# A change to a kernel

A Trainium2 kernel in raw Bass. Each change is traced through the code before it is run; then its result is given, and at the end why.

## The inputs

From the reference program:

~~~python
D_MODEL = 2048
BATCH = 1
SEQ = 256
DEPTH = 2
EPS = 1e-6
M_WIDTH = D_MODEL // 4
M_HEAD_DIM = 128
M_HEADS = M_WIDTH // M_HEAD_DIM
M_CHUNK = 128
M_CONV = 4
S_WIDTH = D_MODEL // 4
S_GROUP = 16
S_GROUPS = S_WIDTH // S_GROUP
S_STATE = 64
S_DT_MIN = 0.001
S_DT_MAX = 0.1
N_WIDTH = D_MODEL - M_WIDTH - S_WIDTH
N_HEAD_DIM = 128
N_HEADS = N_WIDTH // N_HEAD_DIM
N_KV_HEADS = N_HEADS // 4
CMP_BLOCK = 32
CMP_STRIDE = 16
CMP_HIDDEN = N_HEAD_DIM
SLC_BLOCK = 64
SLC_TOPK = 16
WINDOW = 512
Q_BLOCK = 128
ROPE_THETA = 10000.0
NEG_INF = -1e30
FORCED_SCORE = 1e9
D_FF = ((8 * D_MODEL // 3 + 127) // 128) * 128
FFN_CONV = 3
PROJ_SIZES = (2 * M_WIDTH, M_WIDTH, M_WIDTH, M_HEADS, M_HEADS, S_WIDTH, N_WIDTH, 6 * N_KV_HEADS * N_HEAD_DIM, 3 * N_HEADS)
D_PROJ = 4 * M_WIDTH + 2 * M_HEADS + S_WIDTH + N_WIDTH + 6 * N_KV_HEADS * N_HEAD_DIM + 3 * N_HEADS
kernel_name = "hybrid_mlstm_s5_nsa_trunk"
~~~

The reference program's inputs, by name, type and shape:

~~~text
x: float32 [1, 256, 2048]
c: float32 [1, 2048]
positions: int32 [1, 256]
w_ada: float32 [2, 2048, 12288]
b_ada: float32 [2, 12288]
g_pre_mix: float32 [2, 2048]
g_post_mix: float32 [2, 2048]
g_pre_ffn: float32 [2, 2048]
g_post_ffn: float32 [2, 2048]
w_in: float32 [2, 2048, 5152]
w_out: float32 [2, 2048, 2048]
m_conv_w: float32 [2, 4, 1024]
m_conv_b: float32 [2, 1024]
m_i_bias: float32 [2, 4]
m_f_bias: float32 [2, 4]
m_norm_g: float32 [2, 4, 128]
s_lam_re: float32 [2, 32, 64]
s_lam_im: float32 [2, 32, 64]
s_log_dt: float32 [2, 32]
s_b_re: float32 [2, 32, 64, 16]
s_b_im: float32 [2, 32, 64, 16]
s_c_re: float32 [2, 32, 16, 64]
s_c_im: float32 [2, 32, 16, 64]
s_d: float32 [2, 512]
s_w_glu: float32 [2, 512, 512]
s_b_glu: float32 [2, 512]
n_cmp_pos: float32 [2, 2, 32, 128]
n_cmp_w1: float32 [2, 2, 4096, 128]
n_cmp_w2: float32 [2, 2, 128, 128]
f_w_up: float32 [2, 2048, 11008]
f_conv_w: float32 [2, 3, 5504]
f_conv_b: float32 [2, 5504]
f_w_down: float32 [2, 5504, 2048]
~~~

## The kernel

This version passes the check below. Parts that the changes do not touch are left out, as marked.

~~~python
import numpy as np
import concourse.bass as bass
from concourse import mybir
from concourse.alu_op_type import AluOpType as ALU
from contextlib import ExitStack
F32 = mybir.dt.float32
F32R = mybir.dt.float32r
I32 = mybir.dt.int32
ACT = mybir.ActivationFunctionType
AX = mybir.AxisListType
P = 128
D, SEQ, DEPTH = 2048, 256, 2
EPS = 1e-6
KT = D // P
TT = SEQ // P
# ... lines 16 to 20 left out
SQ = ST // UT
SC = 2 * S_GROUP
SL = 4
# ... lines 24 to 29 left out
DFF = ((8 * D // 3 + 127) // 128) * 128
FT = DFF // P
# ... lines 32 to 40 left out
CH = KT * P // 2
KH = KT // 2
RING = 5
SPLIT = 4
# ... lines 45 to 49 left out
C_CMP = 82
N_CMP = 8
C_OUT = C_CMP + N_CMP
C_UP = C_OUT + 2 * KT
C_DOWN = C_UP + 4 * FT
CHUNKS = C_DOWN + 2 * FT
BODY = 20
S_OUT = C_CMP
S_UP = S_OUT + 2 * KT
S_DOWN = S_UP + 4 * FT
NS = S_DOWN + 2 * FT
# ... lines 61 to 63 left out
NXS = 2 * KT + FT
FREE = 5
T_O, T_U, T_Q, T_KV, T_QK, T_V = 0, 4, 8, 16, 28, 36
# ... lines 67 to 74 left out
K_OUT = (*range(8, KT), *range(4, 8), *range(4))
# ... lines 76 to 80 left out
def _ring_places():
    split, raw, at = [], [], 0
# ... lines 83 to 100 left out
UC = 1024
UNITS = 6 * D // UC
UG = UC // P
UCH = KT
# ... lines 105 to 128 left out
def trunk(nc, x, c_cols, pos, consts, aux_d, ada_d, ada_b, glu_d, stream, out):
    with ExitStack() as ctx:
        def sb(name, shape, dt=F32):
            return ctx.enter_context(nc.sbuf_tensor(name, shape, dt))
        xs = sb("xs", [P, TT, D])
        at_xs = nc.sbuf_base - TT * D * 4
        side = nc.alloc_sbuf_tensor_at("side", [P, TT * D], F32, offset=at_xs, align_bytes=32)
        scratch = sb("scratch", [P, 2 * KT * SEQ])
        at = nc.sbuf_base - 2 * KT * SEQ * 4
        hT = nc.alloc_sbuf_tensor_at("hT", [P, KT, 2, SEQ], F32R, offset=at, align_bytes=32)
        hT_hi, hT_lo = hT[:, :, 0, :], hT[:, :, 1, :]
        mix = sb("mix", [P, NMIX, SEQ])
        ring = sb("ring", [P, RING, CH])
        w_hi = sb("w_hi", [P, SPLIT, CH], F32R)
        at_hi = nc.sbuf_base - SPLIT * CH * 4
        w_lo = sb("w_lo", [P, SPLIT, CH], F32R)
        at_lo = nc.sbuf_base - SPLIT * CH * 4
        x_hi = sb("x_hi", [P, 2, SEQ], F32R)
# ... lines 147 to 149 left out
        x_lo = sb("x_lo", [P, 2, SEQ], F32R)
        ff_u = nc.alloc_sbuf_tensor_at("ff_u", [P, 2, SEQ], F32, offset=nc.sbuf_base - 2 * SEQ * 4, align_bytes=32)
        sg24 = nc.alloc_sbuf_tensor_at("sg24", [3 * NH, SEQ], F32, offset=nc.sbuf_base - 2 * SEQ * 4, align_bytes=32)
        ada_w = sb("ada_w", [P, ASLOT, UC])
        ada_acc = sb("ada_acc", [P, 2, UC])
        aux = sb("aux", [P, A_W])
        cst = sb("cst", [P, K_W])
        rope_c = sb("rope_c", [P, SEQ])
        rope_s = sb("rope_s", [P, SEQ])
        mod = sb("mod", [P, 3, KT])
        mod2 = sb("mod2", [P, 3, KT])
        modA = sb("modA", [P, KT])
        gg = sb("gg", [P, KT])
# ... lines 163 to 169 stand in the diff
        d_out = nc.dram_tensor("s5_out_w", (DEPTH, 2, 2, P, SH * P), F32).ap()
        d_own = nc.dram_tensor("s5_own_w", (DEPTH, 2, P, SH * P), F32).ap()
        gates_t = sb("gates_t", [P, TT, 3 * NH])
        gt_d = nc.dram_tensor("gate_rows", (DEPTH, 2, D), F32).ap()
        x_d = nc.dram_tensor("x_kept", (P, TT, D), F32).ap()
        rcol = sb("rcol", [4, 4])
        bcol = sb("bcol", [P, 4, MH])
        att_s = sb("att_s", [P, 2, 16])
        ps = ctx.enter_context(nc.psum_tensor("ps", [P, 8, 512], F32))
        def A(name, a=None, b=None, p=P):
            o, w = A_OFF[name]
            return aux[0:p, o + (a or 0):o + (w if b is None else b)]
        def K(name, a=None, b=None, p=P):
            o, w = K_OFF[name]
            return cst[0:p, o + (a or 0):o + (w if b is None else b)]
        ident, ones = K("ident"), K("ones")
        class Signal:
            def __init__(self, name, per_layer=None):
                self.sem = ctx.enter_context(nc.semaphore(name))
                self.per_layer = per_layer
                self.given = 0
            def by(self, ins, n=1):
                self.given += n
                ins.then_inc(self.sem, n)
                return ins
            def wait(self, eng, l, k):
                eng.wait_ge(self.sem, l * self.per_layer + k)
            def chain(self, eng, l, ins):
                self.by(ins)
                eng.wait_ge(self.sem, self.given)
# ... lines 200 to 206 left out
        w_used = sem("w_used")
# ... lines 208 to 210 left out
        xhi_ready, xlo_ready = sem("xhi_ready"), sem("xlo_ready")
# ... lines 212 to 218 left out
        rms_act = Signal("rms_act", 8)
        rstd = Signal("rstd", 8)
        dve = Signal("dve", DVE_STEPS)
        act = Signal("act", ACT_STEPS)
        x_ready = Signal("x_ready", 4)
        xn_ready = Signal("xn_ready", 4 * XN_PARTS)
        h_tr = Signal("h_tr", 16)
        modA_ready = Signal("modA_ready", 2)
        h_hi = Signal("h_hi", 2 * KT)
# ... lines 228 to 233 stand in the diff
        qk_cv = Signal("qk_cv", 8)
        gate_ev = Signal("gate_ev", 2)
        s5_pd, s5_pa = Signal("s5_pd", 3), Signal("s5_pa", 4)
# ... lines 237 to 264 left out
        m_num, m_inv, m_h, m_ss, m_rs, m_out = (Signal(n, 2) for n in ("m_num", "m_inv", "m_h", "m_ss", "m_rs", "m_out"))
        m_sig, m_qib_ready = Signal("m_sig", 1), Signal("m_qib_ready", 1)
        m_tr = Signal("m_tr", 2)
        ff_tap, ff_conv, ff_gelu, ff_mul = sem("ff_tap"), sem("ff_conv"), sem("ff_gelu"), sem("ff_mul")
        ff_side, ff_sum = sem("ff_side"), sem("ff_sum")
# ... lines 270 to 273 left out
        gt_row = mix[:, W_S5 + 4:W_S5 + 12, :].rearrange("p a b -> p (a b)")
# ... lines 275 to 284 left out
        SP5 = lambda i: s5p[:, i, :]
        xn = mix[:, 0:KT, :].rearrange("p a b -> p (a b)").rearrange("p (t d) -> p t d", t=TT)
        o_gated = mix[:, KT:2 * KT, :].rearrange("p a b -> p (a b)").rearrange("p (t d) -> p t d", t=TT)
# ... lines 288 to 293 stand in the diff
            return (mod2, mod)[n % 2]
        def mod_col(u):
            u = u % UNITS
            m, at = (mod2, (u - 4) * UG) if 4 <= u < 10 else (mod, (u + 2) % UNITS * UG)
            return m[:, :, :].rearrange("p a b -> p (a b)")[:, at:at + UG]
        def mtile(t):
            return mix[:, t, :] if isinstance(t, int) else mix[:, bass.ds(t, 1), :].rearrange("p a b -> p (a b)")
        psf = ps[:, :, :].rearrange("p a b -> p (a b)")
# ... lines 302 to 322 left out
        M_DEN = 16
# ... lines 324 to 328 left out
        def _(sp):
# ... lines 330 to 336 left out
            def load(l, at, src):
                s = at % RING
                before = [q for q in RING_USED if q < at and q % RING == s]
                if at >= RING_OUT + RING:
                    sp.wait_ge(raw_free, l * NS + S_OUT + at - RING_OUT - RING + 1)
                elif before:
# ... lines 343 to 345 left out
                    else:
                        sp.wait_ge(raw_free, l * NS + RING_SPLIT.index(q) + 1)
                elif l:
                    sp.wait_ge(raw_free, l * NS - RING + s + 1)
                else:
                    sp.wait_ge(ada_step, max(n for n in range(HEAD_UNITS * UCH) if n % HEAD_SLOTS == s) + 1)
                to = ring[:, s, :]
                if at in RING_RAW[R_GLU:]:
                    to = to.rearrange("p (k n) -> p k n", k=4)
                sp.dma_start(to, src).then_inc(ring_full[s], 16)
# ... lines 356 to 369 left out
            for l in range(DEPTH):
# ... lines 371 to 388 left out
                with sp.Fori(7, CYCLES) as cyc:
                    for s in range(RING):
                        at = sp.snap(cyc * RING + (l * CHUNKS + C_OUT + s))
                        sp.wait_ge(raw_free, cyc * RING + (l * NS + S_OUT + s - RING + 1))
# ... lines 393 to 400 left out
        def _(pool):
            def wait(sem_, value):
                value = value if isinstance(value, int) else pool.to_reg(value)
                pool.wait_ge(c_in, 16)
                pool.wait_ge(sem_, value)
            def bias(u, a, red):
# ... lines 407 to 430 left out
            for l in range(DEPTH):
# ... lines 432 to 480 left out
                if l < DEPTH - 1:
                    wait(w_used, l * NS + S_DOWN + 1)
                    pool.dma_start(aux[:, :], aux_d[l + 1, :, :]).then_inc(aux_in, 16)
        @block.tensor
        def _(pe):
# ... lines 486 to 489 left out
            def reduce_unit(u, a, free, bank=7, col=0):
# ... lines 491 to 493 left out
                for k in range(UG):
                    m = pe.matmul(ps[:, bank, col + k:col + k + 1], ada_acc[:, a, k * P:(k + 1) * P], ones[:, 0:1], start=True, stop=True)
# ... lines 496 to 506 left out
            def first_proj(l):
                for half in range(2):
                    for b in range(4 * half, 4 * half + 4):
                        for n in range(2):
                            if b == 4 * half:
                                split_ready(l * NS + (2 + half if n else half))
                            if n or b == 0:
                                h_lo.wait(pe, l, min(b + n + 1, 8))
                            for k in (2 * b, 2 * b + 1):
                                ks = slice(k % KH * P, (k % KH + 1) * P)
                                for p, (w, h) in enumerate(((w_hi, hT_hi), (w_hi, hT_lo), (w_lo, hT_hi))):
                                    m = pe.matmul(ps[:, n, 0:SEQ], w[:, 2 * n + half, ks], h[:, k, :],
                                                  start=k == 0 and p == 0, stop=k == KT - 1 and p == 2)
                            if b % 4 == 3 and n == 0:
                                m.then_inc(w_used, 1)
                m.then_inc(w_used, 2)
            def proj(l, c, bank):
                for half in range(2):
                    split_ready(l * NS + c + half)
                    s = (c + half) % SPLIT
                    for kk in range(KH):
                        k = half * KH + kk
                        ks = slice(kk * P, (kk + 1) * P)
                        for p, (w, h) in enumerate(((w_hi, hT_hi), (w_hi, hT_lo), (w_lo, hT_hi))):
# ... lines 531 to 541 stand in the diff
                        for p, (xx, w) in enumerate(((x_hi, w_hi), (x_hi, w_lo), (x_lo, w_hi))):
# ... lines 543 to 549 stand in the diff
                    for j in range(2):
                        if t == 0:
                            pe.wait_ge(xlo_ready, x0 + j + 1)
                        for half in range(2):
                            if t == 0:
                                split_ready(n + 2 * j + half)
# ... lines 556 to 562 stand in the diff
                    if t == 0:
                        first_done.by(m)
            pe.wait_ge(cst_in, 16)
            for u in range(4):
                reduce_unit(u, u % 2, u)
            for l in range(DEPTH):
# ... lines 569 to 755 left out
                for n, t in enumerate(ORDER):
# ... lines 757 to 793 left out
                    if n == MB_TILE:
                        glu_z.wait(pe, l, 4)
                        mg_d.wait(pe, l, 2)
                        for ck in range(2):
                            pe.transpose(ps[:, 7, 4 * ck:4 * ck + 4], rows(3, ck * P, (ck + 1) * P), K("ident", 0, 4, 4))
                        m_row.wait(pe, l, 1)
                        for ck in range(2):
                            m = pe.transpose(ps[:, 7, 8 + 4 * ck:12 + 4 * ck], rows(0, ck * P, (ck + 1) * P), K("ident", 0, 4, 4))
# ... lines 802 to 819 left out
                def piece(j):
                    half = j // KT
                    c = S_OUT + j
                    pe.wait_ge(xlo_ready, l * NXS + j + 1)
                    split_ready(l * NS + c)
                    for t in range(TT):
                        ts_ = slice(t * P, (t + 1) * P)
                        for p, (xx, w) in enumerate(((x_hi, w_hi), (x_hi, w_lo), (x_lo, w_hi))):
                            for b in range(2):
                                m = pe.matmul(ps[:, 4 * t + 2 * half + b, :], xx[:, j % 2, ts_],
                                              w[:, c % SPLIT, b * 512:(b + 1) * 512],
                                              start=j % KT == 0 and p == 0, stop=j == KT - 1 and p == 2)
                    m.then_inc(w_used, 1)
# ... lines 833 to 846 stand in the diff
                                m.then_inc(w_used, 1)
                        if t == 0:
                            first_done.by(m)
                def m_sums(ck, num, den):
                    for h in range(MH):
                        hs, col = slice(h * P, (h + 1) * P), slice(M_DEN + h, M_DEN + h + 1)
                        pe.matmul(ps[:, num, hs], m_swb[ck][:, hs], vm[:, ck, h, :], start=True, stop=ck == 0)
                        m = pe.matmul(ps[:, den, col], m_swb[ck][:, hs], ones[:, 0:1], start=True, stop=ck == 0)
                        if ck:
                            pe.matmul(ps[:, num, hs], m_qib[:, hs], m_C[:, hs], start=False, stop=True)
                            m = pe.matmul(ps[:, den, col], m_qib[:, hs], m_n[:, h:h + 1], start=False, stop=True)
# ... lines 858 to 880 left out
                for h in range(MH):
                    hs = slice(h * P, (h + 1) * P)
# ... lines 883 to 895 left out
                piece(3)
                piece(4)
                m_back(1, 2)
# ... lines 899 to 905 stand in the diff
                for a in range(N_OUT[l]):
                    reduce_unit(U_OUT[l] + a, a, U_OUT[l], 0, a * UG)
                pe.wait_ge(mod_ready, l * UNITS + 10)
                norm_transposes(l, 1)
                def first_up():
                    for half in range(2):
                        for b in range(4 * half, 4 * half + 4):
                            for n in range(2):
                                if b == 4 * half:
                                    split_ready(l * NS + S_UP + (2 + half if n else half))
                                if b == 0:
                                    pe.wait_ge(ff_sum, l * (FREE + 2 * FT) + n + 1)
                                if n or b == 0:
                                    h_lo.wait(pe, l, 8 + min(b + n + 1, 8))
                                s = (S_UP + 2 * n + half) % SPLIT
                                for k in (2 * b, 2 * b + 1):
                                    ks = slice(k % KH * P, (k % KH + 1) * P)
                                    pe.matmul(ps[:, n, :], w_hi[:, s, ks], hT[:, k, :, :], start=k == 0, stop=False)
                                    m = pe.matmul(ps[:, n, SEQ:2 * SEQ], w_lo[:, s, ks], hT_hi[:, k, :],
                                                  start=False, stop=k == KT - 1)
                                if b % 4 == 3 and n == 0:
                                    m.then_inc(w_used, 1)
                    m.then_inc(w_used, 2)
                def wide_proj(n, c, bank, free):
                    for half in range(2):
                        split_ready(n + half)
                        if half == 0:
                            pe.wait_ge(ff_sum, free)
                        s = (c + half) % SPLIT
                        for kk in range(KH):
                            k = half * KH + kk
                            ks = slice(kk * P, (kk + 1) * P)
                            pe.matmul(ps[:, bank, :], w_hi[:, s, ks], hT[:, k, :, :], start=k == 0, stop=False)
                            m = pe.matmul(ps[:, bank, SEQ:2 * SEQ], w_lo[:, s, ks], hT_hi[:, k, :],
                                          start=False, stop=k == KT - 1)
                        m.then_inc(w_used, 1)
                def up(i, k):
                    for col in range(2):
                        c = S_UP + 4 * k + 2 * col
                        wide_proj(l * NS + i * BODY + c, c, (2 * k + col) % FREE,
                                  l * (FREE + 2 * FT) + i * 10 + (2 * k + col + 1))
                first_up()
                for k in range(1, 5):
                    up(0, k)
                reduce_unit(U_UP[l], 0, U_UP[l])
                with pe.Fori(1, N_UP[l]) as i:
                    for k in range(5):
                        up(i, k)
                    reduce_unit(i + U_UP[l], 0, i + U_UP[l])
                if N_UP[l] < 8:
                    with pe.Fori(N_UP[l], 8) as i:
                        for k in range(5):
# ... lines 958 to 967 stand in the diff
                    for k in range(10):
                        down(i, k)
                down(4, 0)
                last_to_tokens(l, (l + 1) * NS - 4, (l + 1) * NXS - 2, NS - 4, FT - 2)
        @block.scalar
        def _(s):
            s.wait_ge(c_in, 16)
            s.activation(cs[:, :], craw[:, :], ACT.Silu).then_inc(cs_ready, 1)
            for n, dst in enumerate((rope_s, rope_c)):
# ... lines 977 to 979 left out
            def apart(sem_, value):
                value = value if isinstance(value, int) else s.to_reg(value)
                s.wait_ge(c_in, 16)
                s.wait_ge(sem_, value)
            for l in range(DEPTH):
                def w_head(c, i=0, used=True, l=l):
                    at = ring_place(c)
                    s.wait_ge(ring_full[at % RING], i * (BODY // RING * 16) + ring_count(l, at))
# ... lines 988 to 998 stand in the diff
                            x_ready.wait(s, l, n - 2 + t + 1)
                        src = xs[:, t, :]
                    else:
                        if t == 0:
                            first_done.wait(s, l, n // 2 + 1)
# ... lines 1004 to 1015 stand in the diff
                    if t == 0:
                        s.wait_ge(w_used, l * NS + S_OUT + KT)
                    half_sq.by(s.activation(junk[:, 0:D // 2], psf[:, t * D:t * D + D // 2], ACT.Square,
                                            accum_out=half_sum[:, t:t + 1]))
                    half_sq.wait(s, l, t + 1)
                    act.chain(s, l, s.activation(half_sum[:, 2 + t:3 + t], half_sum[:, t:t + 1], ACT.Identity,
                                                 bias=K("eps"), scale=1.0 / D))
                def joint(n, l, c):
                    rms(2 * n + 1, 0)
                    if c is not None:
# ... lines 1026 to 1028 left out
                    if c is not None:
# ... lines 1030 to 1033 left out
                def h_evac(n):
                    modA_ready.wait(s, l, n + 1)
                    for b in range(8):
                        h_tr.wait(s, l, 8 * n + b + 1)
                        for k in (2 * b, 2 * b + 1):
                            src = ps[:, b, k % 2 * SEQ:(k % 2 + 1) * SEQ]
                            if b in H_BY_ACT:
                                s.activation(h_t[:, k, :], src, ACT.Identity, bias=modw(n + 1)[:, 1, k:k + 1],
                                             scale=modA[:, k:k + 1])
                            h_hi.by(s.activation(hT_hi[:, k, :], src, ACT.Identity, bias=modw(n + 1)[:, 1, k:k + 1],
                                                 scale=modA[:, k:k + 1]))
# ... lines 1045 to 1047 left out
                def gate_spread(n):
                    s.wait_ge(gt_out, (2 * l + n + 1) * 16)
                    s.dma_start(gt_row, gt_d[l, n, :].partition_broadcast(P)).then_inc(gt_in, 16)
# ... lines 1051 to 1056 left out
                def in_tile(n):
                    s.wait_ge(w_used, l * NS + 2 * n + 2)
                    t, bank = ORDER[n], n % 2
                    src = ps[:, bank, 0:SEQ]
# ... lines 1061 to 1065 left out
                    elif T_QK <= t < T_V:
                        at = A_OFF["m_conv_w"][0] + 4 * (t - T_QK) + 3
# ... lines 1068 to 1071 left out
                    else:
# ... lines 1073 to 1075 left out
                        if n2 is not None:
                            to = rp_buf(n2)[:, t - ROPE_TILES[n2], :]
# ... lines 1078 to 1096 left out
                def in_weights(ut):
# ... lines 1098 to 1103 left out
                    to = slice(ut % 2 * 512, ut % 2 * 512 + 512)
                    s.dma_start(d_in[l, :, ut // 2, :, to].rearrange("r p x -> p r x"), pw_in).then_inc(st_in, 16)
                def out_weights(ut):
# ... lines 1107 to 1109 left out
                    to = slice(ut % 2 * 512, ut % 2 * 512 + 512)
# ... lines 1111 to 1113 left out
                def own_weights(ut):
# ... lines 1115 to 1118 left out
                    src = ps[0:SC, 4, :].rearrange("p (j x) -> p j x", j=SQ)
# ... lines 1120 to 1126 left out
                def s5_gelu(h):
                    raw_used.wait(s, l, R_OUT + 3 * h + 3)
                    y = ps[:, 6 - h, :].rearrange("p (u q n) -> p u q n", u=2, q=SQ)
                    for q in range(SQ):
                        to = mix[SC * q:SC * (q + 1), T_U + 2 * h:T_U + 2 * h + 2, :].rearrange("p a (n s) -> p a n s", s=SL)
# ... lines 1132 to 1134 left out
                def exps(n):
# ... lines 1136 to 1138 left out
                    for h in range(GQ):
                        e = s.activation(pr[:, n % 2, h, 0:nk], pr[:, n % 2, h, 0:nk], ACT.Exp,
                                         bias=att_s[:, n % 2, h:h + 1], accum_out=att_s[:, n % 2, 4 + h:5 + h])
# ... lines 1142 to 1162 left out
                for n in range(NT):
# ... lines 1164 to 1209 left out
                    if n in (ITEM_TILE - 2, ITEM_TILE):
# ... lines 1211 to 1213 left out
                        vt_ev.by(s.activation(vtok[:, a, :, :, :].rearrange("p h s e -> p (h s e)"), ps[:, 4, :], ACT.Copy))
# ... lines 1215 to 1220 left out
                    if n == ITEM_TILE + 1:
                        gate_ev.wait(s, l, 2)
                        act.chain(s, l, s.activation(rows(2), rows(1), ACT.Abs))
                        act.chain(s, l, s.activation(rows(2), rows(2), ACT.Exp, scale=-1.0))
                        mg_a.by(s.activation(rows(2), rows(2), ACT.Ln, bias=1.0))
                    if n == ITEM_TILE + 4:
                        mg_d.wait(s, l, 2)
                        m_row.by(s.activation(rows(0), rows(5), ACT.Exp, scale=-1.0))
                        m_row.by(s.activation(rows(2, P), rows(4, P), ACT.Exp, scale=-1.0, bias=rcol[:, 0:1]))
# ... lines 1230 to 1240 left out
                    if n == MB_TILE:
                        mb_mm.wait(s, l, 1)
                        mb_ev.by(s.activation(bcol[:, :, :].rearrange("p c h -> p (c h)"), ps[:, 7, 0:16], ACT.Copy))
                    if n in (NT - 3, NT - 2):
                        ck = n - NT + 3
                        vt_mm.wait(s, l, 3 + ck)
                        vt_ev.by(s.activation(vm[:, ck, :, :].rearrange("p h e -> p (h e)"), ps[:, 7, :], ACT.Copy))
                def piece(j):
# ... lines 1249 to 1255 stand in the diff
                        hs = slice(h * P, (h + 1) * P)
                        m = s.activation(m_tb[:, hs], ps[:, bank, hs], ACT.Square, scale=m_r[ck][:, h:h + 1],
                                         accum_out=m_ssq[ck][:, h:h + 1])
                    m_ss.by(m)
                    m_ss.wait(s, l, ck + 1)
                    m_rs.by(s.activation(m_q[ck], m_ssq[ck], ACT.Sqrt, bias=K("eps"), scale=1.0 / HD))
                m_dlog.wait(s, l, 1)
                m_exp.by(s.activation(m_dt[0], m_dt[0], ACT.Exp))
                for j in range(2):
                    x_head(j, K_OUT[j])
# ... lines 1266 to 1269 left out
                m_cev.by(s.activation(m_C, ps[:, 7, :], ACT.Copy))
                m_cev.by(s.activation(m_n[:, 0:MH], ps[:, 2, 0:MH], ACT.Copy))
# ... lines 1272 to 1280 left out
                for j in range(5, 2 * KT - 2):
                    if j == KT - 4:
                        m_out.wait(s, l, 2)
# ... lines 1284 to 1287 left out
                joint(0, l, S_UP)
                h_evac(1)
                wo, bo = A_OFF["f_conv_w"][0], A_OFF["f_conv_b"][0]
                def gelu(i, k):
                    t = mtile(i * 5 + k)
                    apart(ff_conv, (l * FT + i * 5 + k) * 2 + 2)
                    s.activation(t, t, ACT.Gelu_apprx_tanh).then_inc(ff_gelu, 1)
                def tap(i, k):
# ... lines 1296 to 1298 left out
                    apart(ff_sum, l * (FREE + 2 * FT) + i * 10 + (FREE + 2 * k + 1))
                    s.activation(mtile(t), ff_a[:, k % 2, :], ACT.Identity, scale=w, bias=b).then_inc(ff_tap, 1)
                def side(i, k, col):
                    if col:
                        apart(ff_mul, l * (FREE + FT) + i * 5 + (FREE + k))
# ... lines 1304 to 1310 stand in the diff
                        gelu(i, k - 1)
                    w_head(c + 1, i)
# ... lines 1313 to 1318 stand in the diff
                    up(0, k, k == 0)
                with s.Fori(1, 8) as i:
# ... lines 1321 to 1340 stand in the diff
                down(4, 0, True)
                gate_spread(1)
                joint(1, l + 1, 0 if l < DEPTH - 1 else None)
        @block.vector
        def _(v):
            def tt(o, a, b, op):
                return v.tensor_tensor(o, a, b, op)
# ... lines 1348 to 1351 left out
            def reduced_angle(step, src, k, r, shifted, scratch):
                step(ts(k, src, TURN, MAGIC, ALU.mult, ALU.add))
                step(ts(k, k, -MAGIC, None, ALU.add, ALU.bypass))
                step(stt(r, k, -PI_1, src, ALU.mult, ALU.add))
# ... lines 1356 to 1370 left out
            pro(ts(mix[:, 0, :], mix[:, 0, :], K("inv_freq"), None, ALU.mult, ALU.bypass))
# ... lines 1372 to 1382 left out
            def ada_finish(u, col, bank=7):
                v.wait_ge(ada_red, u + 1)
                v.tensor_copy(col, ps[:, bank, 0:UG]).then_inc(mod_ready, 1)
            modf = mod[:, :, :].rearrange("p a b -> p (a b)")
# ... lines 1387 to 1406 left out
            for l in range(DEPTH):
                step = lambda ins: dve.chain(v, l, ins)
                def scaled(n, t, l=l):
                    rstd.wait(v, l, 4 * n + t + 1)
                    dve.by(v.reciprocal(stat[:, 4 + t:5 + t], stat[:, 2 + t:3 + t]))
                    v.wait_ge(dve.sem, dve.given)
                    for i in range(XN_PARTS):
                        part = slice(i * D // XN_PARTS, (i + 1) * D // XN_PARTS)
                        xn_ready.by(ts(xn[:, t, part], xs[:, t, part], stat[:, 4 + t:5 + t], None, ALU.mult, ALU.bypass))
# ... lines 1416 to 1418 left out
                def norm_in(n, c):
                    modA_ready.wait(v, l, n + 1)
                    for b in range(8):
# ... lines 1422 to 1424 left out
                        if b not in H_BY_ACT:
# ... lines 1426 to 1428 left out
                            h_tmp.chain(v, l, w)
                        h_lo.by(tt(hT_lo[:, 2 * b:2 * b + 2, :], h_t[:, 2 * b:2 * b + 2, :],
                                   hT_hi[:, 2 * b:2 * b + 2, :].bitcast(F32), ALU.subtract))
                def w_rest(c, i=0, l=l):
# ... lines 1433 to 1441 stand in the diff
                    if t == 0:
                        v.wait_ge(gt_in, (2 * l + 1) * 16)
                    half_sq.wait(v, l, t + 1)
                    gated_out(t, 0, D // 2)
                def residual(n, t):
                    if t == 0:
                        if n == 0:
# ... lines 1449 to 1456 stand in the diff
                    x_ready.wait(v, l, 2 * n + t + 1)
                def joint(n, l, c, units, at, gain):
                    residual(n, 0)
# ... lines 1460 to 1462 left out
                    if units is not None:
                        v.wait_ge(ada_red, units + 2)
                        v.tensor_copy(mod2f[:, at * UG:(at + 2) * UG], ps[:, 0, 0:2 * UG]).then_inc(mod_ready, 2)
# ... lines 1466 to 1625 left out
                def qk_conv(n):
                    t = ORDER[n]
                    src, dst = ps[:, n % 2, 0:SEQ], mix[:, t, :]
                    at = A_OFF["m_conv_w"][0] + 4 * (t - T_QK)
# ... lines 1630 to 1736 left out
                def m_gated(ck, bank):
# ... lines 1738 to 1743 left out
                    m_out.by(d)
# ... lines 1745 to 1747 left out
                        ada_chunk(U_OUT[l] + j // UCH, j % UCH, j // UCH)
                    ada_done[0] = min(ada_done[0] + n, N_OUT[l] * UCH)
                def piece(j):
# ... lines 1751 to 1757 stand in the diff
                m_weights(0, 3)
                m_decay(1)
                m_kt.wait(v, l, 1)
                for h in range(MH):
                    hs = slice(h * P, (h + 1) * P)
# ... lines 1763 to 1788 left out
                for j in range(6, 2 * KT - 2):
                    if j == KT - 4:
                        m_out.wait(v, l, 2)
# ... lines 1792 to 1797 left out
                joint(0, l, S_UP, U_OUT[l], 4, "g_pre_ffn")
                v.sem_inc(ff_mul, FREE)
                v.sem_inc(ff_sum, FREE)
                norm_in(1, S_UP)
                wo = A_OFF["f_conv_w"][0]
                def conv(i, k):
                    t = i * 5 + k
                    g = mtile(t)
                    w = aux[:, wo + 3 * t:wo + 3 * t + 3] if isinstance(t, int) else aux[:, bass.ds(t * 3 + wo, 3)]
                    a = ff_a[:, k % 2, :]
                    v.wait_ge(ff_tap, l * FT + i * 5 + (k + 1))
                    for j in (1, 2):
                        if j == 2:
                            v.wait_ge(ff_conv, (l * FT + i * 5 + k) * 2 + 1)
                        stt(g[:, j:SEQ], a[:, 0:SEQ - j], w[:, 2 - j:3 - j], g[:, j:SEQ], ALU.mult,
                            ALU.add).then_inc(ff_conv, 1)
                def gated(i, k):
                    g = mtile(i * 5 + k)
                    v.wait_ge(ff_gelu, l * FT + i * 5 + (k + 1))
                    v.wait_ge(ff_sum, l * (FREE + 2 * FT) + i * 10 + (FREE + 2 * k + 2))
                    tt(g, g, ff_u[:, k % 5 % 2, :], ALU.mult).then_inc(ff_mul, 1)
                def summed(i, k, col):
# ... lines 1820 to 1826 stand in the diff
                        gated(i, k - 1)
                    w_rest(c + 1, i)
# ... lines 1829 to 1834 stand in the diff
                        u = ada + U_UP[l]
                        if k < 4:
                            for j in range(4 * k, 4 * k + 4):
                                ada_chunk(u, j)
                        else:
                            ada_finish(u, to[:, bass.ds((ada - at) * UG, UG)])
                for k in range(5):
                    up(0, k, k == 0, 0)
                with v.Fori(1, min(N_UP[l], 6)) as i:
                    for k in range(5):
                        up(i, k, False, i)
                if N_UP[l] == 8:
                    with v.Fori(6, 8) as i:
                        for k in range(5):
                            up(i, k, False, i, mod2f, 6)
                else:
                    with v.Fori(N_UP[l], 8) as i:
# ... lines 1852 to 1871 stand in the diff
                        for j in range(UCH * N_DOWN[l] * (10 * i + k) // 40, UCH * N_DOWN[l] * (10 * i + k + 1) // 40):
                            ada_chunk(U_DOWN[l] + j // UCH, j % UCH, j // UCH)
                down(4, 0, True)
# ... lines 1875 to 1877 left out
                    for t in range(TT):
                        residual(1, t)
        wrong = [(str(sg.sem), sg.given, sg.per_layer) for sg in every if sg.given != DEPTH * sg.per_layer]
# ... lines 1881 to 1887 stand in the diff
S5_B = (6, 9, 12, 15)
ITEM_TILE = 27
GT_SLOT = 33
# ... lines 1891 to 1893 left out
def _weights(i):
# ... lines 1895 to 1901 left out
    at = 0
    for c0, n in ((2056, 4), (2568, 8), (3592, 12), (0, 8), (1024, 4), (1536, 4)):
        out[:, at:at + 2 * n] = columns(w_in, c0, n)
        at += 2 * n
    gates = np.zeros((DEPTH, D, P), np.float32)
# ... lines 1907 to 1911 left out
    up = out[:, C_UP:C_DOWN].reshape(DEPTH, FT, 2, 2, P, CH)
    for branch in range(2):
        up[:, :, branch] = columns(i["f_w_up"], branch * DFF, FT).reshape(DEPTH, FT, 2, P, CH)
    out[:, C_DOWN:] = rows(i["f_w_down"], FT)
# ... lines 1916 to 1972 left out
def kernel(**inputs):
# ... lines 1974 to 1976 left out
    ada = i["w_ada"].reshape(DEPTH, UCH, P, UNITS, UC).transpose(0, 3, 1, 2, 4)
# ... lines 1978 to 1995 left out
~~~

## The check

Each version is built for the chip and then run in the instruction-level simulator with its race detector on. The run must end, and the outputs must be finite and agree with the reference within bounds. A version can fail by a data race, a semaphore race, a deadlock, NaN or inf, wrong values, a read of memory that it has not written, or a refusal by the build. The simulator fills memory that was never written with NaN and refuses most reads of bytes that still belong to an earlier tile.

## Change 1, to the kernel above

~~~diff
--- before.py
+++ after.py
@@ -163,7 +163,7 @@
         cs = sb("cs", [P, KT])
         craw = sb("craw", [P, KT])
         stat = sb("stat", [P, 8])
-        half_sum = sb("half_sum", [P, 4])
+        half_sum = sb("half_sum", [P, 6])
         s5p = sb("s5p", [P, 22, ST])
         apow = sb("apow", [P, 2, ST, SL + 1])
         d_in = nc.dram_tensor("s5_in_w", (DEPTH, 2, 2, P, SH * P), F32).ap()
@@ -228,6 +228,7 @@
         h_tmp = Signal("h_tmp", 2 * (8 - len(H_BY_ACT)))
         h_lo = Signal("h_lo", 16)
         first_done, half_sq = Signal("first_done", 2), Signal("half_sq", 2)
+        sq_near, gate_far = Signal("sq_near", 4), Signal("gate_far", 4)
         gg_ready = Signal("gg_ready", 2)
         gt_out, gt_in = sem("gt_out"), sem("gt_in")
         in_ev = Signal("in_ev", NT)
@@ -288,6 +289,16 @@
         hflat = scratch[:, 0:2 * D]
         h_t = mix[:, KT:2 * KT, :]
         junk = mix[:, 2 * KT:2 * KT + 8, :].rearrange("p a b -> p (a b)")
+        LAST = 4
+        def x_out(j):
+            k = j - (2 * KT - LAST)
+            if 0 <= k < LAST - 2:
+                return hT_hi[:, k, :], hT_lo[:, k, :]
+            return x_hi[:, j % 2, :], x_lo[:, j % 2, :]
+        def joint_parts(n):
+            a = 0 if n else D // 2
+            m = (a + D) // 2
+            return slice(a, m), slice(m, D)
         def raw(n):
             return ring[:, RING_RAW[n] % RING, :]
         def modw(n):
@@ -531,11 +542,13 @@
                             m = pe.matmul(ps[:, bank, 0:SEQ], w[:, s, ks], h[:, k, :],
                                           start=k == 0 and p == 0, stop=k == KT - 1 and p == 2)
                     m.then_inc(w_used, 1)
-            def to_tokens(n, x0, c, k):
-                xs_ = k % 2
+            def to_tokens(n, x0, c, k, summed=None):
+                xs_ = (k + 1) % 2
                 pe.wait_ge(xlo_ready, x0 + 1)
-                for half in range(2):
+                for half in (range(2) if summed is None else (1, 0)):
                     split_ready(n + half)
+                    if summed is not None:
+                        pe.wait_ge(ff_sum, summed if half == 0 else summed - 2)
                     s = (c + half) % SPLIT
                     for t in range(TT):
                         ts_ = slice(t * P, (t + 1) * P)
@@ -543,7 +556,10 @@
                             for b in range(2):
                                 m = pe.matmul(ps[:, 4 * t + 2 * half + b, :], xx[:, xs_, ts_], w[:, s, b * 512:(b + 1) * 512],
                                               start=k == 0 and p == 0, stop=False)
-                    m.then_inc(w_used, 1)
+                    if summed is None:
+                        m.then_inc(w_used, 1)
+                    elif half == 0:
+                        m.then_inc(w_used, 2)
             def last_to_tokens(l, n, x0, c, k):
                 for t in range(TT):
                     ts_ = slice(t * P, (t + 1) * P)
@@ -556,7 +572,7 @@
                             s = (c + 2 * j + half) % SPLIT
                             for p, (xx, w) in enumerate(((x_hi, w_hi), (x_hi, w_lo), (x_lo, w_hi))):
                                 for b in range(2):
-                                    m = pe.matmul(ps[:, 4 * t + 2 * half + b, :], xx[:, (k + j) % 2, ts_],
+                                    m = pe.matmul(ps[:, 4 * t + 2 * half + b, :], xx[:, (k + j + 1) % 2, ts_],
                                                   w[:, s, b * 512:(b + 1) * 512], start=False, stop=j == 1 and p == 2)
                             if t:
                                 m.then_inc(w_used, 1)
@@ -833,14 +849,15 @@
                 def last_pieces():
                     for t in range(TT):
                         ts_ = slice(t * P, (t + 1) * P)
-                        for j in (2 * KT - 2, 2 * KT - 1):
+                        for j in range(2 * KT - LAST, 2 * KT):
                             c = S_OUT + j
+                            hi, lo = x_out(j)
                             if t == 0:
                                 pe.wait_ge(xlo_ready, l * NXS + j + 1)
                                 split_ready(l * NS + c)
-                            for p, (xx, w) in enumerate(((x_hi, w_hi), (x_hi, w_lo), (x_lo, w_hi))):
+                            for p, (xx, w) in enumerate(((hi, w_hi), (hi, w_lo), (lo, w_hi))):
                                 for b in range(2):
-                                    m = pe.matmul(ps[:, 4 * t + 2 + b, :], xx[:, j % 2, ts_],
+                                    m = pe.matmul(ps[:, 4 * t + 2 + b, :], xx[:, ts_],
                                                   w[:, c % SPLIT, b * 512:(b + 1) * 512], start=False,
                                                   stop=j == 2 * KT - 1 and p == 2)
                             if t:
@@ -899,7 +916,7 @@
                 for j in range(5, KT):
                     piece(j)
                 m_out.wait(pe, l, 2)
-                for j in range(KT, 2 * KT - 2):
+                for j in range(KT, 2 * KT - LAST):
                     piece(j)
                 last_pieces()
                 x_ready.wait(pe, l, 1)
@@ -958,10 +975,10 @@
                             up(i, k)
                 for k in range(3):
                     up(8, k)
-                pe.wait_ge(ff_mul, (l + 1) * (FREE + FT))
                 def down(i, k, peeled=False):
                     c = S_DOWN + 2 * k
-                    to_tokens(l * NS + i * BODY + c, l * NXS + i * 10 + (2 * KT + k), c, k if peeled else k + 2)
+                    to_tokens(l * NS + i * BODY + c, l * NXS + i * 10 + (2 * KT + k), c, k if peeled else k + 2,
+                              (l + 1) * (FREE + 2 * FT) if peeled and k == 0 else None)
                 for k in range(10):
                     down(0, k, peeled=True)
                 with pe.Fori(1, 4) as i:
@@ -988,11 +1005,19 @@
                     if used:
                         s.wait_ge(w_used, l * NS + i * BODY + (c - SPLIT + 1))
                     s.activation(w_hi[:, c % SPLIT, :], ring[:, at % RING, :], ACT.Copy).then_inc(hi_ready, 1)
-                def x_head(k, t, used=None):
+                def x_head(k, t, used=None, flip=0):
                     src = mtile(t)
                     if used is not None:
                         apart(w_used, used)
-                    s.activation(x_hi[:, k % 2, :], src, ACT.Copy).then_inc(xhi_ready, 1)
+                    s.activation(x_hi[:, (k + flip) % 2, :], src, ACT.Copy).then_inc(xhi_ready, 1)
+                def x_head_out(j):
+                    if j < 2 * KT - LAST:
+                        apart(w_used, l * NS + S_OUT + j - 1)
+                    elif j < 2 * KT - 2:
+                        m_out.wait(s, l, 2)
+                    else:
+                        apart(w_used, l * NS + S_OUT + j - LAST + 1)
+                    s.activation(x_out(j)[0], mtile(K_OUT[j % KT]), ACT.Copy).then_inc(xhi_ready, 1)
                 def rms(n, t, l=l):
                     if n % 2 == 0:
                         if n or l:
@@ -1004,12 +1029,19 @@
                         else:
                             s.wait_ge(w_used, l * NS + (S_UP if n == 1 else NS))
                         src = psf[:, t * D:(t + 1) * D]
-                    if n == 1:
-                        rms_act.by(s.activation(junk[:, D // 2:D], src[:, D // 2:D], ACT.Square, accum_out=stat[:, t:t + 1]))
-                        bias = half_sum[:, 2 + t:3 + t]
+                    bias = K("eps")
+                    if n % 2:
+                        j, col = n // 2, half_sum[:, 4 + t:5 + t]
+                        near, far = joint_parts(j)
+                        sq_near.by(s.activation(junk[:, near], src[:, near], ACT.Square, accum_out=col))
+                        sq_near.wait(s, l, 2 * j + t + 1)
+                        act.chain(s, l, s.activation(col, col, ACT.Identity, scale=1.0 / D,
+                                                     bias=bias if j else half_sum[:, 2 + t:3 + t]))
+                        bias = col
+                        gate_far.wait(s, l, 2 * j + t + 1)
+                        rms_act.by(s.activation(junk[:, far], src[:, far], ACT.Square, accum_out=stat[:, t:t + 1]))
                     else:
                         rms_act.by(s.activation(junk, src, ACT.Square, accum_out=stat[:, t:t + 1]))
-                        bias = K("eps")
                     rms_act.wait(s, l, 2 * n + t + 1)
                     rstd.by(s.activation(stat[:, 2 + t:3 + t], stat[:, t:t + 1], ACT.Sqrt, bias=bias, scale=1.0 / D))
                 def first_half(t):
@@ -1249,7 +1281,7 @@
                     if j + AHEAD < 2 * KT:
                         w_head(S_OUT + j + AHEAD)
                     if j + 2 < 2 * KT:
-                        x_head(j, K_OUT[(j + 2) % KT], l * NS + S_OUT + j + 1)
+                        x_head_out(j + 2)
                 def m_root(ck, bank):
                     m_inv.wait(s, l, ck + 1)
                     for h in range(MH):
@@ -1304,7 +1336,7 @@
                     apart(w_used, l * NS + i * BODY + (S_UP + 4 * k + 2 * col + 2))
                     s.activation((ff_a, ff_u)[col][:, k % 2, :], ps[:, (2 * k + col) % FREE, SEQ:2 * SEQ], ACT.Copy
                                  ).then_inc(ff_side, 1)
-                def up(i, k, first=False):
+                def up(i, k, first=False, last=False):
                     c = S_UP + 4 * k + AHEAD
                     w_head(c, i)
                     if not first:
@@ -1313,6 +1345,9 @@
                     side(i, k, 0)
                     w_head(c + 2, i)
                     tap(i, k)
+                    if last:
+                        s.wait_ge(ff_mul, (l + 1) * (FREE + FT) - 1)
+                        x_head(0, 0, flip=1)
                     w_head(c + 3, i)
                     side(i, k, 1)
                 for k in range(5):
@@ -1321,20 +1356,19 @@
                     for k in range(5):
                         up(i, k)
                 for k in range(3):
-                    up(8, k)
+                    up(8, k, last=k == 2)
                 gelu(8, 2)
+                x_head(1, 1, flip=1)
                 s.wait_ge(ff_mul, (l + 1) * (FREE + FT))
-                for k in range(2):
-                    x_head(k, k)
                 gate_row(1)
                 def down(i, k, last=False):
                     c = S_DOWN + 2 * k + AHEAD
                     w_head(c, i)
                     if last:
-                        x_head(k, i * 10 + (k + 2), l * NS + i * BODY + (S_DOWN + 2 * k + 2))
+                        x_head(k, i * 10 + (k + 2), l * NS + i * BODY + (S_DOWN + 2 * k + 2), 1)
                     w_head(c + 1, i)
                     if not last:
-                        x_head(k, i * 10 + (k + 2), l * NS + i * BODY + (S_DOWN + 2 * k + 2))
+                        x_head(k, i * 10 + (k + 2), l * NS + i * BODY + (S_DOWN + 2 * k + 2), 1)
                 with s.Fori(0, 4) as i:
                     for k in range(10):
                         down(i, k)
@@ -1433,9 +1467,14 @@
                     v.wait_ge(hi_ready, l * NS + i * BODY + (c + 1))
                     tt(w_lo[:, c % SPLIT, :], ring[:, ring_place(c) % RING, :], w_hi[:, c % SPLIT, :].bitcast(F32),
                        ALU.subtract).then_inc(raw_free, 1)
-                def x_rest(k, t, n):
+                def x_rest(k, t, n, flip=0):
                     v.wait_ge(xhi_ready, n + 1)
-                    tt(x_lo[:, k % 2, :], mtile(t), x_hi[:, k % 2, :].bitcast(F32), ALU.subtract).then_inc(xlo_ready, 1)
+                    to = (k + flip) % 2
+                    tt(x_lo[:, to, :], mtile(t), x_hi[:, to, :].bitcast(F32), ALU.subtract).then_inc(xlo_ready, 1)
+                def x_rest_out(j):
+                    hi, lo = x_out(j)
+                    v.wait_ge(xhi_ready, l * NXS + j + 1)
+                    tt(lo, mtile(K_OUT[j % KT]), hi.bitcast(F32), ALU.subtract).then_inc(xlo_ready, 1)
                 def gated_out(t, a, b):
                     step(tt(o_gated[:, t, a:b], psf[:, t * D + a:t * D + b], gt_row[:, a:b], ALU.mult))
                 def first_half(t):
@@ -1449,8 +1488,15 @@
                             v.wait_ge(x_back, l * 16 + 16)
                         else:
                             v.wait_ge(gt_in, (2 * l + 2) * 16)
-                    rms_act.wait(v, l, 4 * n + 2 + t + 1)
-                    gated_out(t, D // 2 if n == 0 else 0, D)
+                    if t == 0:
+                        first_done.wait(v, l, n + 1)
+                    else:
+                        v.wait_ge(w_used, l * NS + (S_UP if n == 0 else NS))
+                    near, far = joint_parts(n)
+                    gate_far.by(tt(o_gated[:, t, far], psf[:, t * D + far.start:t * D + far.stop], gt_row[:, far], ALU.mult))
+                    sq_near.wait(v, l, 2 * n + t + 1)
+                    gated_out(t, near.start, near.stop)
+                    gate_far.wait(v, l, 2 * n + t + 1)
                     rstd.wait(v, l, 4 * n + 2 + t + 1)
                     step(v.reciprocal(stat[:, 6 + t:7 + t], stat[:, 2 + t:3 + t]))
                     x_ready.by(stt(xs[:, t, :], o_gated[:, t, :], stat[:, 6 + t:7 + t], xs[:, t, :], ALU.mult, ALU.add))
@@ -1751,7 +1797,7 @@
                     if j + AHEAD < 2 * KT:
                         w_rest(S_OUT + j + AHEAD)
                     if j + 2 < 2 * KT:
-                        x_rest(j, K_OUT[(j + 2) % KT], l * NXS + j + 2)
+                        x_rest_out(j + 2)
                 ns_y.wait(v, l, 4)
                 for j in range(2):
                     x_rest(j, K_OUT[j], l * NXS + j)
@@ -1820,7 +1866,7 @@
                     v.wait_ge(ff_side, l * (2 * FT) + i * 10 + (2 * k + col + 1))
                     o = (ff_a, ff_u)[col][:, k % 2, :]
                     tt(o, o, ps[:, (2 * k + col) % FREE, 0:SEQ], ALU.add).then_inc(ff_sum, 1)
-                def up(i, k, first=False, ada=None, to=modf, at=0):
+                def up(i, k, first=False, ada=None, to=modf, at=0, last=False):
                     c = S_UP + 4 * k + AHEAD
                     w_rest(c, i)
                     if not first:
@@ -1829,6 +1875,8 @@
                     summed(i, k, 0)
                     w_rest(c + 2, i)
                     conv(i, k)
+                    if last:
+                        x_rest(0, 0, l * NXS + 2 * KT, 1)
                     w_rest(c + 3, i)
                     summed(i, k, 1)
                     if ada is not None:
@@ -1852,20 +1900,19 @@
                         for k in range(5):
                             up(i, k)
                 for k in range(3):
-                    up(8, k)
+                    up(8, k, last=k == 2)
                 gated(8, 2)
+                v.wait_ge(ff_mul, (l + 1) * (FREE + FT))
+                x_rest(1, 1, l * NXS + 2 * KT + 1, 1)
                 gate_gain(1, "g_post_ffn")
-                v.wait_ge(ff_mul, (l + 1) * (FREE + FT))
-                for k in range(2):
-                    x_rest(k, k, l * NXS + 2 * KT + k)
                 def down(i, k, last=False):
                     c = S_DOWN + 2 * k + AHEAD
                     w_rest(c, i)
                     if last:
-                        x_rest(k, i * 10 + (k + 2), l * NXS + i * 10 + (2 * KT + k + 2))
+                        x_rest(k, i * 10 + (k + 2), l * NXS + i * 10 + (2 * KT + k + 2), 1)
                     w_rest(c + 1, i)
                     if not last:
-                        x_rest(k, i * 10 + (k + 2), l * NXS + i * 10 + (2 * KT + k + 2))
+                        x_rest(k, i * 10 + (k + 2), l * NXS + i * 10 + (2 * KT + k + 2), 1)
                 for i in range(4):
                     for k in range(10):
                         down(i, k)
@@ -1881,7 +1928,7 @@
         assert not wrong, wrong
 ROPE_TILES = [T_KC, T_KS, T_KW, T_Q, T_Q + 2, T_Q + 4, T_Q + 6]
 ROPE_STEPS = (8, 12)
-DVE_STEPS, ACT_STEPS = 211, 4
+DVE_STEPS, ACT_STEPS = 211, 8
 H_BY_ACT = (2, 5, 7)
 ROPE_OF = {t + h: n for n, t in enumerate(ROPE_TILES) for h in range(2)}
 ROPE_AT = [ORDER.index(t + 1) + 1 for t in ROPE_TILES[1:]]
~~~

### Trace

1. Hunks in diff order.
- `half_sum` grows from 4 to 6 columns. New signals `sq_near` and `gate_far` have 4 per layer.
- `x_out(j)` puts operands 28 and 29 in `hT` slots 0 and 1, with 30 and 31 in `x_hi`/`x_lo`. `joint_parts` splits the columns.
- `to_tokens` flips parity. With `summed` it takes half 1 first, waits `ff_sum`, and gives `w_used` 2 at once.
- `last_to_tokens` flips parity. `last_pieces` covers four pieces.
- PE drops `pe.wait_ge(ff_mul, (l + 1) * (FREE + FT))`.
- Scalar gets `x_head_out`, a split `rms`, and early `x_head(0, 0)` and `x_head(1, 1)`.
- Vector gets `x_rest_out`, a reordered `residual`, an early `x_rest(0, 0)`, and `x_rest(1, 1)` before `gate_gain`.
- `ACT_STEPS` goes from 4 to 8.

2. Counts. `rms` runs with odd n for n=1,3 and t=0,1, so it adds four `act.chain` per layer: 4+4=8. `sq_near` waits are 1,2 then 3,4, and `gate_far` has the same numbers. `residual` still has one `gated_out` step plus the reciprocal, so 211 stands.

3. Arithmetic of the root. For j=0, `col` becomes near/D + `half_sum[:, 2+t]`, which already holds first/D + eps. Then Sqrt takes far/D + `col`. For j=1 the bias is eps and near is 0:1024. Both sums cover all 2048 columns once.

4. Do the Scalar and Vector reads collide in PSUM? In joint 0 at t=0, near is bank 2 and far is bank 3. Scalar squares bank 2 while Vector multiplies bank 3. Vector enters bank 2 after `sq_near.wait`, and Scalar enters bank 3 after `gate_far.wait`. Joint 1 uses banks 0,1 and 2,3 the same way; t=1 adds four. PE's t=1 work touches other banks than t=0. Vector's own guards are `first_done.wait(v, l, n + 1)` and `w_used`. The Trainium skill asks for separation by bank, and these waits give it.

5. Can the joint deadlock? Scalar at t=0 waits for `gate_far`, which needs `first_done` and the gate row, neither coming from a later Scalar line shown. For t=1 the `w_rest` placement inside Vector's `joint` is left out, so that order is not established.

6. Last output pieces. Operand 28 goes to `hT_hi[:, 0]`, after `m_out.wait(s, l, 2)`. Operand 30 writes `x_hi[0]`, last read by piece 26, and waits `S_OUT + 27`, so pieces 0..26 are done. Operand 31 waits `S_OUT + 28`. Weight chunk 31 waits for `w_used` of `S_OUT + 28`, so all four slots hold chunks 28..31, and t=1 frees them. `hT` slots 0 and 1 are rewritten by `h_evac(1)` only after `h_tr`, from PE transposes behind these matmuls. The scratch tenants of columns 0:1024 are on lines left out.

7. Parity in the down phase. Tile n now sits in slot (n+1)%2. Tile 0 is in slot 1 and tile 1 in slot 0. `down(k)` writes tile k+2 to (k+1)%2. Tile 40 is read with k=2, slot 1. Tile 41 is read at (41+1)%2=0, and tile 42 at slot 1, where Scalar's last `x_head` with k=0 put it. All agree.

8. Early tile 0. FT=43, so `up(8, 2)` is tile 42 and uses `ff_u` slot 0. `x_rest(0)` writes `x_lo[1]`, which is `ff_u` slot 1, last read by `gated(8, 1)`. Scalar waits for `ff_mul` total minus 1, which counts tiles 0..41. That wait also follows gelu(8,1), hence conv(8,1). `ff_a`'s placement is left out; if it shares `x_hi`, slot 1 is free as well. `x_head(1, 1)` follows `gelu(8, 2)`, after conv(8,2). `x_rest(1, 1)` follows the full `ff_mul`.

9. PSUM in down(0,0). Tile 41 uses banks 2,3 and tile 42 uses banks 4,0. Half 1 writes banks 2,3,6,7 at `ff_sum` total minus 2, when tile 41 is summed. Half 0 writes 0,1,4,5 at the full total. Bank 7's `ada_finish` lies earlier on Vector than those sums. The start flags hit each bank once. `w_used` rises by 2 after both halves, which meets `S_DOWN + 2` for `x_head`.

10. Who else relied on the removed wait? Pool, at the end of layer 0, does `wait(w_used, l * NS + S_DOWN + 1)` and then `pool.dma_start(aux[:, :], aux_d[l + 1, :, :])`. This overwrites all of `aux` once PE has finished its first down chunk. So every layer-0 read of `aux` must precede that count.

11. Reads of `aux` late in the FFN: `tap(8, 2)` and `conv(8, 2)` read the conv weights. Both come before `summed(8, 2, 1)`, hence before full `ff_sum`, so they are covered. `gate_gain(1, "g_post_ffn")` reads a per-layer gain. The body of `gate_gain` is left out, but the gain differs by layer, and `aux` is the table loaded per layer through `aux_d`.

12. Old order on Vector: `gated(8, 2)`, `gate_gain(1, ...)`, wait, then `x_rest(0)`. PE's down(0,0) waited for `xlo_ready` of tile 0, which came behind `gate_gain`. So `w_used = S_DOWN + 1` implied that the gain had been read.

13. New order on Vector in layer 0: conv(8,2), `x_rest(0, 0, ...)`, `w_rest(c + 3)`, `summed(8, 2, 1)`, `gated(8, 2)`, wait `ff_mul`, `x_rest(1, 1)`, `gate_gain`. PE's down(0,0) needs `xlo_ready` 2·16+1 = 33, the two chunk splits, and `ff_sum` = 5+86 = 91. All can be met by `summed(8, 2, 1)`, before `gate_gain`. PE then raises `w_used` to S_DOWN+2, and Pool's wait passes. Nothing from `gate_gain` reaches PE or Pool on this path: `x_rest(1)` feeds only down(0,1) and itself precedes `gate_gain`.

14. Could Pool be held otherwise? Its preceding lines are partly left out, but the printed guard on the DMA is only `w_used`. The engines run independently, so the `aux` write and the gain read are unordered, whichever lands first.

15. Weighing. The parity, bank and count changes close. The layer-0 reload of `aux` against `gate_gain(1, "g_post_ffn")` has lost its ordering, and the race detector should report it at the end of the first layer's up phase. The unseen joint order and scratch tenants are lesser doubts. The forecast is a data race.

Verdict before the run: it fails with a data race (chance of passing: 7 in 100).

### Result

The version passed the check.

## Why change 1 passed

A near version failed with a data race:

~~~text
PsumBankConflict: PSUM bank conflict (core 0): DVE READ(ps) and the earlier Activation READ(ps) both use PSUM bank 2, partitions 0-31, and nothing orders them: the earlier instruction is Activation instruction #453 and engine DVE is only synchronized with Activation instructions through #452.
Prior Instruction I-13394 : ACT Activation wait:S[first_done]>=1 out=[dt.float32@mix_set+9216:[[14336, 128], [1, 1024]], dt.float32@stat_set:[[8, 128], [1, 1]]] in=[dt.float32@ps_set+1024:[[4096, 128], [1, 1024]], 0, 1, 0] func=ActivationFunctionType.Square  update:S[rms_act]++1
[cut]
~~~

From that version to this one (the hunks that bear on the fault; 2 others are left out):

~~~diff
--- before.py
+++ after.py
@@ -229,4 +229,5 @@
         h_lo = Signal("h_lo", 16)
         first_done, half_sq = Signal("first_done", 2), Signal("half_sq", 2)
+        sq_near, gate_far = Signal("sq_near", 4), Signal("gate_far", 4)
         gg_ready = Signal("gg_ready", 2)
         gt_out, gt_in = sem("gt_out"), sem("gt_in")
@@ -295,4 +296,8 @@
                 return hT_hi[:, k, :], hT_lo[:, k, :]
             return x_hi[:, j % 2, :], x_lo[:, j % 2, :]
+        def joint_parts(n):
+            a = 0 if n else D // 2
+            m = (a + D) // 2
+            return slice(a, m), slice(m, D)
         def raw(n):
             return ring[:, RING_RAW[n] % RING, :]
@@ -1025,10 +1030,17 @@
                             s.wait_ge(w_used, l * NS + (S_UP if n == 1 else NS))
                         src = psf[:, t * D:(t + 1) * D]
-                    if n == 1:
-                        rms_act.by(s.activation(junk[:, D // 2:D], src[:, D // 2:D], ACT.Square, accum_out=stat[:, t:t + 1]))
-                        bias = half_sum[:, 2 + t:3 + t]
+                    bias = K("eps")
+                    if n % 2:
+                        j, col = n // 2, half_sum[:, 4 + t:5 + t]
+                        near, far = joint_parts(j)
+                        sq_near.by(s.activation(junk[:, near], src[:, near], ACT.Square, accum_out=col))
+                        sq_near.wait(s, l, 2 * j + t + 1)
+                        act.chain(s, l, s.activation(col, col, ACT.Identity, scale=1.0 / D,
+                                                     bias=bias if j else half_sum[:, 2 + t:3 + t]))
+                        bias = col
+                        gate_far.wait(s, l, 2 * j + t + 1)
+                        rms_act.by(s.activation(junk[:, far], src[:, far], ACT.Square, accum_out=stat[:, t:t + 1]))
                     else:
                         rms_act.by(s.activation(junk, src, ACT.Square, accum_out=stat[:, t:t + 1]))
-                        bias = K("eps")
                     rms_act.wait(s, l, 2 * n + t + 1)
                     rstd.by(s.activation(stat[:, 2 + t:3 + t], stat[:, t:t + 1], ACT.Sqrt, bias=bias, scale=1.0 / D))
@@ -1481,5 +1493,9 @@
                     else:
                         v.wait_ge(w_used, l * NS + (S_UP if n == 0 else NS))
-                    gated_out(t, D // 2 if n == 0 else 0, D)
+                    near, far = joint_parts(n)
+                    gate_far.by(tt(o_gated[:, t, far], psf[:, t * D + far.start:t * D + far.stop], gt_row[:, far], ALU.mult))
+                    sq_near.wait(v, l, 2 * n + t + 1)
+                    gated_out(t, near.start, near.stop)
+                    gate_far.wait(v, l, 2 * n + t + 1)
                     rstd.wait(v, l, 4 * n + 2 + t + 1)
                     step(v.reciprocal(stat[:, 6 + t:7 + t], stat[:, 2 + t:3 + t]))
~~~

The easiest break is the joint, where Scalar squares PSUM columns that Vector also multiplies by the gate row. The near version already let Vector start on `first_done` or `w_used`. Its `gated_out(t, D // 2 if n == 0 else 0, D)` then overlapped Scalar's one Square over `src[:, D // 2:D]`. The message names that pair: Activation read #453, 1024 columns from column 1024 (banks 2 and 3), and a DVE read of bank 2 synchronized only through #452.

This version splits the columns. In joint 0, t=0, near is 1024 to 1535 (bank 2) and far is 1536 to 2047 (bank 3). Vector multiplies far first, then `sq_near.wait(v, l, 2 * n + t + 1)` holds it out of near until Scalar has squared it. `gate_far.wait(s, l, 2 * j + t + 1)` holds Scalar out of far until Vector has finished. Joint 1 does the same with banks 0,1 and 2,3, and t=1 adds four. The kernel before the change was protected by `rms_act.wait(v, l, 4 * n + 2 + t + 1)`, which made Vector wait for the whole Square.

The deciding rule stands in the message and in the Trainium skill's PSUM page: two engines may not use one bank and quadrant at once, reads against reads included.

On a chip. No chip run of this version is shown, and a pass in the simulator leaves that open.

The trace in hindsight. Steps 14 and 15 went wrong. Step 10 also started from a false premise: the removed `ff_mul` wait never covered `gate_gain`, because `gated(8, 2)` gives the last `ff_mul` before it. Its claim that every layer-0 read of `aux` must precede that `w_used` count holds only if Pool has no other wait. The orders and counts in steps 12 and 13 are right. Step 11 took `gate_gain(1, "g_post_ffn")` to read `aux` although its body is not printed, and step 14 called `w_used` the only guard although Pool's lines before `pool.dma_start(aux[:, :], aux_d[l + 1, :, :])` are mostly left out. The narrower fact does hold: `x_rest(0, 0, ...)` used to follow `gate_gain` on Vector and now precedes it, so `xlo_ready` for tile 0 no longer orders `gate_gain` before PE's first down chunk. From that an open question follows, not a race. The detector reported none, so in the passing version the reload and any gain read are ordered elsewhere or do not touch the same bytes; which of the two is not shown.

The printed code gave a reason for caution: the conflict needed an unprinted read and the absence of any unprinted wait, yet step 15 made it the forecast at a 7 percent chance of passing. Step 4 had closed the bank conflict correctly, and steps 2, 3, 7 and 9 recount correctly.

To carry over. When two engines are made to share a PSUM range in turns, check by bank that each has a wait on the other's finish before it crosses over. Where a reordering seems to free a buffer reload, a forecast of a race needs both the read and the reloading engine's earlier waits in print.
